# A change to a kernel

A Trainium2 kernel in Tile. Each change is traced through the code before it is run; then its result is given, and at the end why.

## The inputs

From the reference program:

~~~python
D_MODEL = 1024
BATCH = 1
SEQ = 512
DEPTH = 2
GRID_W = 64
CTX_LEN = 256
EPS = 1e-6
N_MIXERS = 3
POOL_SLOT, ATTN_SLOT, SGU_SLOT = 0, 1, 2
N_POOL_LAYERS = len(range(POOL_SLOT, DEPTH, N_MIXERS))
N_ATTN_LAYERS = len(range(ATTN_SLOT, DEPTH, N_MIXERS))
N_SGU_LAYERS = len(range(SGU_SLOT, DEPTH, N_MIXERS))
CTX_LAST_READER = max([i for i in range(DEPTH) if i % N_MIXERS == ATTN_SLOT], default=-1)
POOL_WINDOWS = (2, 4, 8, 16)
POOL_GROUPS = len(POOL_WINDOWS)
POOL_CH = D_MODEL // POOL_GROUPS
HEAD_DIM = 64
N_Q_HEADS = D_MODEL // HEAD_DIM
N_KV_HEADS = 4
Q_PER_KV = N_Q_HEADS // N_KV_HEADS
Q_DIM = N_Q_HEADS * HEAD_DIM
KV_DIM = N_KV_HEADS * HEAD_DIM
QKV_DIM = Q_DIM + 2 * KV_DIM
ROPE_THETA = 10000.0
ROPE_AXIS_DIM = HEAD_DIM // 2
Q_BLOCK = 128
CHUNK = 128
SGU_WIDTH = D_MODEL
SGU_CH = 128
SGU_GROUPS = SGU_WIDTH // SGU_CH
N_EXPERT_GROUPS = 4
EXPERTS_PER_GROUP = 4
N_EXPERTS = N_EXPERT_GROUPS * EXPERTS_PER_GROUP
TOPK_IN_GROUP = 2
D_EXPERT = 256
def setup_inputs(seed=0):
    out = dict(first_inputs(seed))
    for name, value in second_inputs(seed + 1).items():
        if name != "x":
            out[name + "_2"] = value
    return out
def setup_inputs(seed=0):
    import zlib
    import numpy as np
    out = dict(_drawn_inputs(seed))
    spreads = {}
    factors = {'norm1_g': 4.539,
     'pool_ls': 3.415,
     'attn_qg': 8.0,
     'attn_kg': 8.0,
     'moe_brg': 20.754,
     'moe_bre': 37.401,
     'norm2_g': 6.733,
     'pool_b': 3.188,
     'ffn_conv_b_2': 20.933,
     'norm_gains_2': 4.614}
    for name, (base, spread) in spreads.items():
        noise = np.random.default_rng([zlib.crc32(name.encode()), seed]).standard_normal(out[name].shape)
        drawn = base * np.exp(spread * noise) if base else spread * noise
        out[name] = __import__('jax').numpy.asarray(drawn.astype(out[name].dtype))
    for name, factor in factors.items():
        out[name] = (out[name] * factor).astype(out[name].dtype)
    return out
~~~

## The kernel

This version passes the check below. Parts that the changes do not touch are left out, as marked.

~~~python
import math
import numpy as np
import concourse.bass as bass
import concourse.mybir as mybir
from concourse.masks import make_identity
F32 = mybir.dt.float32
F32R = mybir.dt.float32r
F16 = mybir.dt.float16
BF16 = mybir.dt.bfloat16
I32 = mybir.dt.int32
AF = mybir.ActivationFunctionType
ALU = mybir.AluOpType
# ... lines 13 to 16 left out
T = 512
TC = 256
# ... lines 19 to 42 left out
def build(tc, A, out, stop=None, dbg=None):
    nc = tc.nc
    V, S, G, PE = nc.vector, nc.scalar, nc.gpsimd, nc.tensor
# ... lines 46 to 96 left out
        n = nm("sm")
        return smp.tile(shape, dt, tag=tag or n, name=n)
    def gsm(shape, dt=F32, tag=None):
        n = nm("g")
        return ph.g.tile(shape, dt, tag=tag or n, name=n)
    mm = PE.matmul
    def bc(ap, shape):
        return ap.to_broadcast(shape)
    ident = const.tile([128, 128], F32, name="ident")
    make_identity(nc, ident)
    vec = const.tile([128, NVEC], F32, name="vec")
    S.dma_start(vec, A["vec"])
    zero1 = const.tile([128, 1], F32, name="zero1")
    V.memset(zero1, 0.0)
    zero8 = const.tile([128, 8], F32, name="zero8")
    V.memset(zero8, 0.0)
    ones = const.tile([128, 1], F32, name="ones")
    V.memset(ones, 1.0)
    ones128 = const.tile([128, 128], F32, name="ones128")
    V.memset(ones128, 1.0)
    def vc(name, i=0, n=1):
        o = _VEC[name] + i
        return vec[:, o : o + n]
    def dump(name, ap):
        if dbg is not None and name in dbg:
            nc.sync.dma_start(dbg[name], ap)
    x = pers.tile([128, NCH, T], F32, name="x")
    for h in range(2):
        nc.sync.dma_start(x[:, 4 * h : 4 * h + 4, :], A["xT"][:, 4 * h : 4 * h + 4, :])
    def transpose(dst, src, idt=None):
        return PE.transpose(dst, src, ident if idt is None else idt)
    epst = const.tile([128, 1], F32, name="epst")
    V.memset(epst, EPS)
    rends = []
    def rstd_from(ss, scale, shape, tag, o=None):
        wide_ = shape[1] > 32
        def tmp(sfx):
            return t2(n=shape[1]) if wide_ else sm(shape, tag=tag + sfx)
        r = tmp("_r")
        sq = S.activation(r, ss, AF.Sqrt, scale=scale, bias=epst)
        y = tmp("_y")
        V.reciprocal(y, r)
        q = tmp("_q")
        V.scalar_tensor_tensor(q, y, -0.5, y, op0=ALU.mult, op1=ALU.mult)
        V.tensor_scalar(r, ss, scale, EPS, op0=ALU.mult, op1=ALU.add)
        V.tensor_tensor(q, q, r, op=ALU.mult)
        if o is None:
            o = sm(shape, tag=tag + "_o")
        rends[:] = sq, V.scalar_tensor_tensor(o, q, 1.5, y, op0=ALU.add, op1=ALU.mult)
        return o
    def sqrt_table(after):
        with tc.issue_after(after.ins):
            S.activation(sm([128, 1], tag="tbl"), epst, AF.Sqrt)
    def bcast(r, n):
        ps = PS()
        for b in range(n // 128):
            transpose(ps[:, b * 128 : b * 128 + 128], r[:, b : b + 1].to_broadcast([128, 128]))
        return ps
    class SumSq:
        def __init__(self, n, engs=(G, V), last=False):
            self.n, self.engs, self.acc, self.k, self.last = n, engs, {}, 0, last
        def add(self, ap):
            i = self.k % len(self.engs) if not self.last or self.k < NCH - 1 else len(self.engs)
            self.k += 1
            if i not in self.acc:
                self.acc[i] = t2()
                sq = S.activation(self.acc[i][:, : self.n], ap, AF.Square)
            else:
                q = t2()
                sq = S.activation(q[:, : self.n], ap, AF.Square)
                self.engs[i].tensor_tensor(self.acc[i][:, : self.n], self.acc[i][:, : self.n], q[:, : self.n], op=ALU.add)
            return sq
        def compact(self, tag):
            nb, na = self.n // 128, len(self.acc)
            ps = PS()
            for i in range(na):
                for b in range(nb):
                    mm(ps[:, b : b + 1], self.acc[i][:, b * 128 : b * 128 + 128], ones,
                       start=(i == 0 and b == 0), stop=(i == na - 1 and b == nb - 1))
            return rstd_from(ps[:, :nb], 1.0 / D, [128, nb], tag)
    class PairSq:
        def __init__(self, last=False):
            self.acc, self.k, self.last = ([], []), [0, 0], last
        def add(self, hf, ap, eng=G):
            acc = self.acc[hf]
            self.k[hf] += 1
            q = t2()
            ends = {"S": S.activation(q.rearrange("p (c t) -> p c t", c=2), ap, AF.Square)}
            a, b = q[:, 0:256], q[:, 256:512]
            if self.last and self.k[hf] == 4:
                acc += [a, b]
            elif not acc:
                ends[eng] = eng.tensor_tensor(a, a, b, op=ALU.add)
                acc.append(a)
            else:
                for v in (a, b):
                    ends[eng] = eng.tensor_tensor(acc[0], acc[0], v, op=ALU.add)
            return ends
        def compact(self, tag, hfs=(0, 1)):
            ps = PS()
            todo = [(2 * n + b, a[:, 128 * b : 128 * b + 128])
                    for n, hf in enumerate(hfs) for a in self.acc[hf] for b in range(2)]
            for n, (o, a) in enumerate(todo):
                mm(ps[:, o : o + 1], a, ones, start=n == 0, stop=n == len(todo) - 1)
            w = 2 * len(hfs)
            return rstd_from(ps[:, :w], 1.0 / D, [128, w], tag)
    def u4(dt=F32):
        return rawp.tile([128, 1024], dt, tag="raw", name=nm("raw"))
    nsplit = [0]
    gates = []
    def l4(dt=F32):
        return lop.tile([128, 1024], dt, tag="lo", name=nm("lo"))
    def split_w(raw, eng=None):
        hi = hip.tile([128, 1024], F32R, tag="hi", name=nm("hi"))
        lo = l4(F32R)
        if eng is None:
            eng = G if nsplit[0] % 4 == 3 else V
            nsplit[0] += 1
        with contextlib.ExitStack() as st:
            for g in gates.pop(0) if gates else ():
                st.enter_context(tc.issue_after(g.ins))
            S.copy(hi, raw)
            eng.tensor_tensor(lo, raw, hi, op=ALU.subtract)
        return hi, lo
    nraw = [0]
    last_load = [None]
    hold = []
    ring = []
    def load_raw(src, n=2048):
        us = []
        for o in range(0, n, 1024):
            k = nraw[0] % (NRAW + 2 * len(ring))
            nraw[0] += 1
            if k < NRAW:
                raw = u4()
            else:
                k -= NRAW
                raw = ring[k // 2][:, k % 2 * 1024 : k % 2 * 1024 + 1024]
            d = nc.sync.dma_start(raw, src[:, o : o + 1024])
            if hold:
                tc.add_manual_dep(d.ins, hold.pop().ins.name, mybir.DependencyInfo(
                    mybir.DependencyClass.Sync, mybir.DependencyReason.DATA), reason="after the fetch")
            last_load[0] = tc.keep_in_program_order(d)
            us.append(raw)
        return us
    class Stream:
        def __init__(self, l, ads):
            self.seq, self.got, self.ads = [], {}, ads
            half_ = lambda u: slice(2048 * u, 2048 * u + 2048)
            for e in ("a", "b", "c") + tuple(range(NEXP + 1)):
                if e in range(NEXP):
                    self.seq += [(("gu", e, u), A["mgu"][l, e, :, half_(u)]) for u in range(2)]
                if e in range(1, NEXP + 1):
                    self.seq.append((("dn", e - 1), A["mdn"][l, e - 1]))
                for l_, nb in ads.get(e, ()):
                    self.seq += [(("ad", l_, nb, u), A["wmod"][l_, nb, :, half_(u)]) for u in range(2)]
        def more(self, n):
            for k, src in self.seq[:n]:
                self.got[k] = load_raw(src)
            del self.seq[:n]
        def take(self, k):
            return self.got.pop(k)
        def side(self, k):
            for b in self.ads.get(k, ()):
                adaln_mm(*b, self)
            for b in self.ads.get(k, ()):
                adaln_end(*b)
    def mm3(ps, ahi, alo, bhi, blo, start, stop):
        mm(ps, ahi, bhi, start=start, stop=False)
        mm(ps, ahi, blo, start=False, stop=False)
        return mm(ps, alo, bhi, start=False, stop=stop)
    cs = const.tile([128, NCH, 32], F32, name="cs")
    V.memset(cs, 0.0)
    S.activation(cs[:, :, 0], vc("c", 0, 8), AF.Silu)
# ... lines 271 to 278 left out
    def adaln_mm(l, nb, st=None, got=None):
        ps = PS()
        if not st and got is None:
# ... lines 282 to 312 left out
    ring.append(ph.rawx.tile([128, 2048], F32, tag="raw", name="rawx"))
    ring.extend(s8() for _ in range(5))
# ... lines 315 to 319 left out
    def wide():
# ... lines 321 to 324 left out
    def stats(r):
        xr, n, _ = rows[r]
        ss = SumSq(n)
        for c in range(NCH):
            ss.add(xr[:, c, :])
        return ss
# ... lines 331 to 349 left out
    def pool_pre(r, g):
        xr, n, _ = rows[r]
        k, w = padded(n)
        hps[r, g] = []
        for j in range(2 // k):
            hp = wide()
            for o in range(k):
                G.memset(hp[:, o * (16 + n) : o * (16 + n) + 16], 0.0)
            G.memset(hp[:, w - 8 : w], 0.0)
# ... lines 359 to 364 left out
            hps[r, g].append(hp)
    def pool_win(r, g):
        xr, n, _ = rows[r]
# ... lines 368 to 370 left out
        for hp in hps.pop((r, g)):
            cur = wide()
# ... lines 373 to 378 left out
            if k == 1:
                ends = cur[:, 16 : 2 * n].rearrange("p (a b) -> p a b", a=2)[:, :, 0:8]
                cr = corr[:, g, :].rearrange("p (a b) -> p a b", a=2)
                V.tensor_tensor(ends, ends, cr, op=ALU.mult)
            else:
                for o in (0, 8):
                    ends = cv[:, :, o // 8 * (n - 8) : o // 8 * (n - 8) + 8]
                    V.tensor_tensor(ends, ends, bc(corr[:, g, None, o : o + 8], [128, k, 8]), op=ALU.mult)
# ... lines 387 to 391 left out
    def pool_back(r, g):
        xr, n, _ = rows[r]
# ... lines 394 to 407 left out
    G.iota(rowi_i, pattern=[[1, 128]], base=0, channel_multiplier=0)
    G.iota(coli_i, pattern=[[0, 1]], base=0, channel_multiplier=1)
# ... lines 410 to 412 left out
    V.tensor_scalar(tri, rowi, coli, None, op0=ALU.is_gt)
# ... lines 414 to 427 left out
    def moe_start(l, segs, cap):
# ... lines 429 to 431 left out
        for xr, n, r in segs:
# ... lines 433 to 435 left out
            st.segs.append(q)
# ... lines 437 to 444 left out
        st.trs, st.ends, st.wgu = [], None, {}
# ... lines 446 to 450 left out
    def moe_chunk(st, i, c):
        q = st.segs[i]
        if q.psl is None:
            q.psl = PS()
            q.hts = [s8() for _ in range(NCH * q.n // 2048)]
# ... lines 456 to 488 left out
    def moe_close(st, i):
# ... lines 490 to 504 left out
        dgs = t2() if st.direct else wide()
# ... lines 506 to 509 left out
        V.tensor_tensor(lg, lg, bc(q.cst, [128, nb, 20]), op=ALU.add)
        def tr(b):
            pts = []
            def first_():
                for h_ in range(2):
# ... lines 515 to 517 left out
                    pts.append(pt)
            def second():
# ... lines 520 to 523 left out
                (G if len(st.segs) > 1 else S).dma_start(st.h2d[(q.tb0 + b) * 128 : (q.tb0 + b) * 128 + 128, :], ht)
            return first_, second
        def tr_pe(b):
            pts = []
            def first_():
                for h_ in range(2):
# ... lines 530 to 533 left out
                    pts.append(pt)
            def second():
# ... lines 536 to 542 left out
                st.ht.append(ht)
# ... lines 544 to 550 left out
    def moe_weights(st, wst, e, eng, us=(0, 1)):
        for u in us:
            raw = wst.take(("gu", e, u))
            st.wgu[e, u] = [split_w(r, eng=eng) for r in raw]
            wst.more(1)
    def moe_run(st, wst):
# ... lines 557 to 581 left out
        V.scalar_tensor_tensor(e2, oh1, NEG, e4, op0=ALU.mult, op1=ALU.add)
# ... lines 583 to 615 left out
        V.reduce_sum(nob, nobc, axis=AX.X)
        inc = gsm([128, 16], tag="inc")
        V.tensor_tensor_scan(inc, nob, zero1.to_broadcast([128, 16]), 0.0, op0=ALU.add, op1=ALU.add)
        ovb = gsm([128, 16], tag="ovb")
        V.tensor_tensor(ovb, inc, nob, op=ALU.subtract)
        V.scalar_tensor_tensor(ovb, ovb, float(cap), ebn[cap], op0=ALU.mult, op1=ALU.add)
# ... lines 622 to 626 left out
        V.tensor_tensor(sl, sl, pos, op=ALU.add)
# ... lines 628 to 630 left out
        V.reduce_sum(slf, pm, axis=AX.X)
# ... lines 632 to 640 left out
        V.reduce_sum(blk, ge, axis=AX.X)
# ... lines 642 to 709 left out
        def gather_rows(dst, col, src=h2d):
            return G.indirect_dma_start(out=dst, out_offset=None, in_=src[:, :],
# ... lines 712 to 716 left out
        def rows_t(e):
            xx = s8r()
            src = xg.pop(e) if e in xg else None
            for h_ in range(2):
                pt = PS()
                for c in range(4):
                    cc = 4 * h_ + c
                    if src is None:
# ... lines 725 to 757 left out
        def down(e):
# ... lines 759 to 761 left out
            for k in range(2):
                hi, lo = split_w(raw[k], eng=V)
# ... lines 764 to 776 left out
            for nb_ in range(2):
                hi, lo = (ye[e][0:cap, 1024 * i + 512 * nb_ : 1024 * i + 512 * nb_ + 512] for i in range(2))
                st.ends = (S.activation(hi, py[nb_][0:cap, :], AF.Copy, scale=w),
                           V.scalar_tensor_tensor(lo, py[nb_][0:cap, :], w, hi, op0=ALU.mult, op1=ALU.subtract))
        ye, ysum = {}, {}
        def fetch(q):
            ys = []
            for b in range(q.nb):
# ... lines 785 to 787 left out
                ys.append(y)
# ... lines 789 to 799 left out
            if q is segs[0]:
                hold[:] = [g_]
            return sums
        def onehots(q, dt=F32R):
            q.P, q.acc = [], {}
            for k in range(NLAST):
# ... lines 806 to 809 left out
                q.P.append(p_)
        def accumulate(q, c):
            q.acc[c] = ps = PS()
# ... lines 813 to 827 left out
        for e in range(NEXP + 1):
# ... lines 829 to 849 left out
            if e < NEXP:
                ends = st.ends
            wst.side(e)
        sums(ends, range(3))
# ... lines 854 to 910 left out
        sums(st.ends, range(3, 4))
        def finish(i, ss, chunk=None):
# ... lines 913 to 915 left out
            def step(c):
                if c not in q.acc:
                    accumulate(q, c)
                ps = q.acc.pop(c)
# ... lines 920 to 926 left out
                sq = ss.add(xs)
# ... lines 928 to 969 left out
    sss.append(stats(1))
# ... lines 971 to 1023 left out
    class Slabs:
        def __init__(self, nch, n=T):
# ... lines 1026 to 1028 left out
            self.h = [s8r() for _ in range(nt)]
            self.l = [s8r() for _ in range(nt)]
# ... lines 1031 to 1039 left out
    def norm_split(r, ss):
        xr, n, _ = rows[r]
        rbp = bcast(ss.compact(f"n1_{r}"), n)
        if r == 0:
            gates.extend([tuple(rends)] * 2)
# ... lines 1045 to 1047 left out
        for c in range(NCH):
# ... lines 1049 to 1052 left out
            if r == 0 and c == 1:
                gates.extend([(hs["end_s"], hs["end"])] * 2)
# ... lines 1055 to 1059 left out
    ss = SumSq(T, (V,))
    for f in fin(0, ss):
# ... lines 1062 to 1066 left out
    hx = norm_split(0, ss)
    def ctx_steps():
        sums((hs["end_s"], hs["end"]))
        ss = SumSq(TC, (V,))
        steps = fin(1, ss)
# ... lines 1072 to 1076 left out
        hs[1] = norm_split(1, ss)
# ... lines 1078 to 1087 left out
    def units(kc):
        o, k = [], 0
        while k < kc:
            o.append((k, min(4, kc - k)))
# ... lines 1092 to 1095 left out
    class Pre:
        def __init__(self, src, sizes):
            self.src, self.sizes, self.units = src, sizes, []
        def load(self):
            o = 0
            for n in self.sizes:
                self.units.append((load_raw(self.src[:, o : o + n], n), []))
                o += n
            self.todo = [(raw, got, s_) for (raw, got), n in zip(self.units, self.sizes) for s_ in range(n // 1024)]
        def __call__(self, eng=None):
            if self.src is None:
# ... lines 1107 to 1109 left out
            if self.todo:
                raw, got, s_ = self.todo.pop(0)
                got.append(split_w(raw[s_], eng=eng))
# ... lines 1113 to 1115 left out
    def halves_fm(wsrc, nb, kc, rhs, consume, first, pre, m):
        banks = [PS() for _ in range(4)]
        parts = []
        for k0, nk in units(kc):
            for s_, (hi, lo) in enumerate(unit(wsrc(nb)[:, k0 * 512 : (k0 + nk) * 512], nk * 512, pre)):
                for kk in range(2):
                    parts.append((k0 + 2 * s_ + kk, hi, lo, kk * 512))
        for hf in range(2):
# ... lines 1124 to 1137 left out
            for f in range(4):
                for part in parts[-2:]:
                    one(f, part)
                if hf == 1:
                    if f == 0 and first is not None:
                        first()
                    consume(nb, f, banks[f])
    def gemm_fm(wsrc, blocks, kc, rhs, consume, n=T, fill=nothing, first=None, pre=None, after=None):
# ... lines 1146 to 1150 left out
        for nb in blocks:
            banks = [None] * 4
            for ui, (k0, nk) in enumerate(us):
                parts = []
                for s_, (hi, lo) in enumerate(unit(wsrc(nb)[:, k0 * 512 : (k0 + nk) * 512], nk * 512, pre)):
                    for kk in range(2):
                        parts.append((k0 + 2 * s_ + kk, hi, lo, kk * 512))
                def one(f, part):
                    k, hi, lo, o = part
                    if banks[f] is None:
# ... lines 1161 to 1164 left out
                if ui == len(us) - 1:
                    for f in range(4):
                        for part in parts:
                            one(f, part)
                        if first is not None:
# ... lines 1170 to 1178 left out
    def gemm_8(wsrc, kc, rhs, consume):
        banks = [PS() for _ in range(8)]
# ... lines 1181 to 1201 left out
    def finish_h(banks, kc, parts, m, nf, j0):
# ... lines 1203 to 1227 left out
        if m.nxt is None:
# ... lines 1229 to 1231 left out
    def gemm_8h(wsrc, kc, rhs, m):
        banks = [[PS() for _ in range(4)] for _ in range(2)]
# ... lines 1234 to 1245 left out
    def gemm_4h(wsrc, rhs, m, fill):
        for nb in range(2):
            banks = [[PS() for _ in range(2)] for _ in range(2)]
            last = []
            for ui, (k0, nk) in enumerate(units(8)):
                parts = []
                for s_, (hi, lo) in enumerate(unit(wsrc(nb)[:, k0 * 512 : (k0 + nk) * 512], nk * 512, None)):
                    for kk in range(2):
                        k = k0 + 2 * s_ + kk
                        parts.append((k, hi, lo) + rhs(k) + (kk * 512,))
                if nb:
                    last += parts
                elif ui == 0:
# ... lines 1259 to 1272 left out
    def gemm_tm(wsrc, blocks, kc, lhs, ntb, consume, fill=nothing, first=None, then=None, pre=None):
        us = units(kc)
        for nb in blocks:
            banks = [PS() for _ in range(ntb)]
            kept = []
            for ui, (k0, nk) in enumerate(us):
                parts = []
                for s_, (hi, lo) in enumerate(unit(wsrc(nb)[:, k0 * 512 : (k0 + nk) * 512], nk * 512, pre)):
                    for kk in range(2):
                        parts.append((k0 + 2 * s_ + kk, hi, lo, kk * 512))
# ... lines 1283 to 1288 left out
                if last:
                    for tb in range(ntb):
                        for part in parts:
                            one(tb, part)
                        if first is not None:
# ... lines 1294 to 1302 left out
            if then:
                lhs2, ntb2, consume2 = then
                banks2 = [PS() for _ in range(ntb2)]
# ... lines 1306 to 1336 left out
    def head_norm(ps, nh, rs=None, eng=V):
        w = nh * 64
        if rs is None:
            rs = head_rstd(ps, nh)
        qn = t2()
        eng.tensor_tensor(qn[:, :w].rearrange("p (h e) -> p h e", e=64), ps[:, :w].rearrange("p (h e) -> p h e", e=64),
                          bc(rs.rearrange("p (h o) -> p h o", o=1), [128, nh, 64]), op=ALU.mult)
        return qn
    def apply_rope(dst, qn, nh, j, tb, eng=V):
        w = nh * 64
        ra = t2()
        eng.tensor_tensor(ra[:, :w].rearrange("p (h e) -> p h e", e=64), qn[:, :w].rearrange("p (h e) -> p h e", e=64),
                          bc(rt.c[:, j, tb : tb + 1, :], [128, nh, 64]), op=ALU.mult)
        rb_ = t2()
        for hf in range(2):
# ... lines 1352 to 1354 left out
            eng.tensor_tensor(dst_, src, bc(tbl, [128, nh, 2, 16]), op=ALU.mult)
        G.tensor_tensor(dst, ra[:, :w], rb_[:, :w], op=ALU.add)
# ... lines 1357 to 1367 left out
    def q_rest(nb, tb, src, rs, eng):
        qn = head_norm(src, 8, rs, eng)
        qr = t2()
        apply_rope(qr, qn, 8, 0, tb, eng)
# ... lines 1372 to 1374 left out
        lastg[:] = [G.tensor_tensor(q4[:, :, 64:128], qv, q4[:, :, 0:64], op=ALU.subtract)]
# ... lines 1376 to 1386 left out
    def k_stack(kvh):
# ... lines 1388 to 1391 left out
        G.tensor_copy(kv4[:, :, 64:128], kv4[:, :, 0:64])
        G.tensor_tensor(kv4[:, :, 128:192], ksrc, kv4[:, :, 0:64], op=ALU.subtract)
        lastg[:] = [G.memset(kv4[:, :, 192:256].bitcast(F32), 0.0)]
# ... lines 1395 to 1405 left out
    qst = [s8r() for _ in range(4)]
# ... lines 1407 to 1440 left out
    def maxima(t):
# ... lines 1442 to 1447 left out
        st_[t].append(nmx)
# ... lines 1449 to 1458 left out
    def p_trans(t):
# ... lines 1460 to 1462 left out
        for half, nk in ((0, 4), (1, 2)):
# ... lines 1464 to 1467 left out
            pts.append(pt)
# ... lines 1469 to 1475 left out
    def pv(t):
# ... lines 1477 to 1502 left out
        V.tensor_tensor(och(c), po_.pop(c), rdb, op=ALU.mult)
# ... lines 1504 to 1514 left out
    def adaln_rows(j):
        w = adraw.pop(j)
        G.tensor_tensor(w, w, crow, op=ALU.mult)
# ... lines 1518 to 1524 left out
    for t in range(NT_ + LV + 3):
# ... lines 1526 to 1540 left out
        if 0 <= u < NT_ and u % 2:
            pv(u - 1)
            if u % 8 == 7:
                norm_a(u // 8)
        if u >= 8 and u % 8 == 1:
            norm_b(u // 8 - 1)
        if t < NT_:
            if t % 8 in (3, 5) and t < 56:
                q_trans(2 * (t // 8) + 2 + t % 8 // 5)
            kv, w = divmod(t, 16)
            if kv < 3 and w == 5:
                k_stack(kv + 1)
            if kv < 3 and w in (8, 9, 11):
                k_trans(kv + 1, {8: 0, 9: 1, 11: 2}[w])
            for j in [j for j in range(32) if adt[j] == t]:
                with tc.issue_after(gate_[t].ins), tc.issue_after(lastg[0].ins):
                    adaln_rows(j)
            if t < 28 and t % 7 == 3:
                q_rest(1, t // 7, *qlater[t // 7], G)
    phg.close()
    phs.close()
    phs.enter_context(phase(rawx=2, g=1))
    ring.extend(ph.rawx.tile([128, 2048], F32, tag="raw", name=nm("rawx")) for _ in range(2))
    mst = moe_start(1, rows[:1], 96)
    moe_shift(mst, 0)
    moe_shift_rows(mst, 0)
    ring.extend(s8() for _ in range(5))
    g1 = shift(1, 2, 0)
    def wo_out(c, ps):
        V.scalar_tensor_tensor(x[:, c, :], ps, g1[:, c : c + 1], x[:, c, :], op0=ALU.mult, op1=ALU.add)
        moe_chunk(mst, 0, c)
    def split_to(src):
        ph_, pl_ = t2r(), t2r()
        S.copy(ph_, src)
        V.tensor_tensor(pl_, src, ph_, op=ALU.subtract)
        return ph_, pl_
    gemm_8(A["wo"], 8, lambda k: split_to(och(k)), wo_out)
    if stop == "attn":
        dump("xa1", x)
        phs.close()
        es.close()
        return
    def gains(i, j, c):
        return vc("gains", 32 * i + 8 * j + c)
    def split_x(c, h, i, j):
        S.activation(h.hi(c), x[:, c, :], AF.Copy, scale=gains(i, j, c))
        V.scalar_tensor_tensor(h.lo(c), x[:, c, :], gains(i, j, c), h.hi(c), op0=ALU.mult, op1=ALU.subtract)
    wst = Stream(1, {})
    wst.more(9)
    moe_weights(mst, wst, 0, G, (0,))
    moe_close(mst, 0)
    for a in mst.trs:
        a[0]()
    fin, _ = moe_run(mst, wst)
    h = Slabs(NCH)
    ss = SumSq(T, (G,))
    pre = Pre(A["sbqkv"][4], [2048, 2048])
    pre.load()
    for c, f in enumerate(fin(0, ss, lambda c: split_x(c, h, 0, 0))):
        f()
        if c % 2:
            pre()
    phs.close()
    dump("xb1", x)
    if stop == "moe1":
        es.close()
        return
    def token_factor(ss, tag):
        rs = ss.compact(tag)
        rbp = bcast(rs, T)
        rb_ = smp.tile([128, T], F32, tag="rb4", name=nm("rbs"))
        S.copy(rb_, rbp)
        return rs, rb_
    class Mout:
        def __init__(self, i, j, nxt, pre=nothing):
            self.i, self.j, self.nxt, self.pre = i, j, nxt, pre
            self.t = [s8(), s8()]
            self.ss = PairSq(last=True)
            self.todo, self.ends = [], {}
        def pair(self, j, hf):
            return self.t[hf][:, 512 * j : 512 * j + 512].rearrange("p (c t) -> p c t", c=2)
        def take(self, j, hf, ps):
            pv = ps.rearrange("p (c t) -> p c t", c=2)
            ends = self.ss.add(hf, pv, V if hf == 0 or self.nxt is None else G)
            g_ = vc("gains", 32 * self.i + 8 * self.j + 2 * j, 2)
            def gain():
                if last and j > 1:
                    for c in range(2):
                        S.activation(self.pair(j, hf)[:, c], pv[:, c], AF.Copy, scale=g_[:, c : c + 1])
                else:
                    V.tensor_tensor(self.pair(j, hf), pv, bc(g_[:, :, None], [128, 2, 256]), op=ALU.mult)
            last = hf and self.nxt is None
            if not last:
                return gain()
            self.todo.append(gain)
            self.ends.update(ends)
        def sums(self, hf):
            with contextlib.ExitStack() as st:
                for f in self.todo:
                    if f is self.todo[0]:
                        for e in self.ends.values():
                            st.enter_context(tc.issue_after(e.ins))
                    f()
            self.rs = self.ss.compact("sw", (hf,))
        def spread(self, hf):
            self.rb = PS()
            for b in range(2):
                last = transpose(self.rb[:, b * 128 : b * 128 + 128], self.rs[:, b : b + 1].to_broadcast([128, 128]))
            return last
        def update(self, hf):
            ts = slice(256 * hf, 256 * hf + 256)
            if hf == 0 and self.nxt:
                self.h = Slabs(NCH)
                self.ss2 = PairSq()
            xp = lambda j: x[:, 2 * j : 2 * j + 2, ts]
            for j in range(4):
                mv, xs = self.pair(j, hf), xp(j)
                V.tensor_tensor(mv, mv, bc(self.rb[:, None, 0:256], [128, 2, 256]), op=ALU.mult)
                (G if j in X_POOL else V).tensor_tensor(xs, xs, mv, op=ALU.add)
                if self.nxt is None:
                    nc.sync.dma_start(out[:, 2 * j : 2 * j + 2, ts], xs)
                    continue
                for c in (2 * j, 2 * j + 1):
                    g_ = gains(*self.nxt, c)
                    S.activation(self.h.hi(c)[:, ts], x[:, c, ts], AF.Copy, scale=g_)
                    V.scalar_tensor_tensor(self.h.lo(c)[:, ts], x[:, c, ts], g_, self.h.hi(c)[:, ts],
                                           op0=ALU.mult, op1=ALU.subtract)
            def late():
                for j in range(4):
                    if self.nxt:
                        self.ss2.add(hf, xp(j))
            return late
    def conv_ffn(i, m, nxt, w):
        tf = {}
        def first():
            tf["b"] = token_factor(m0.ss2, "ff")[1]
        prod = [s8() for _ in range(6)]
        def pch(k):
            return prod[k // 4][:, (k % 4) * 512 : (k % 4) * 512 + 512]
        gate = {}
        def conv(ch, ps):
            w = lambda t_: vc("conv_w", 132 * i + 44 * t_ + ch)
            hh = t2()
            V.tensor_tensor(hh[:, 0:T], ps, tf["b"], op=ALU.mult)
            a = t2()
            S.activation(a[:, 0:T], hh[:, 0:T], AF.Identity, scale=w(2), bias=vc("conv_b", 44 * i + ch))
            V.scalar_tensor_tensor(a[:, 1:T], hh[:, 0 : T - 1], w(1), a[:, 1:T], op0=ALU.mult, op1=ALU.add)
            V.scalar_tensor_tensor(a[:, 2:T], hh[:, 0 : T - 2], w(0), a[:, 2:T], op0=ALU.mult, op1=ALU.add)
            return a
        def take(nb, f, ps):
            ch = _ff_chunk(nb, f)
            a = conv(ch, ps)
            if f < 2:
                S.activation(a[:, 0:T], a[:, 0:T], AF.Silu)
                gate[f] = a
            else:
                V.tensor_tensor(pch(2 * nb + f - 2), gate[f - 2][:, 0:T], a[:, 0:T], op=ALU.mult)
        m0 = m
        def rhs(k):
            if k in ahead:
                return ahead.pop(k)
            if k == NFF - 4:
                end.extend([s8r(), s8r()])
            if k >= NFF - 4:
                ph_, pl_ = (e[:, (k - NFF + 4) * 512 : (k - NFF + 4) * 512 + 512] for e in end)
            else:
                ph_, pl_ = t2r(), t2r()
            S.copy(ph_, pch(k))
            V.tensor_tensor(pl_, pch(k), ph_, op=ALU.subtract)
            return ph_, pl_
        up = lambda nb: A["up"][i, nb]
        gemm_fm(up, range(10), 8, m.h, take, first=first, pre=m.pre, after=m)
        ahead = {}
        end = []
        for k in range(2):
            ahead[k] = rhs(k)
        gemm_fm(up, range(10, 11), 8, m.h, take)
        m = Mout(i, 3, nxt, Pre(w, [2048, 2048]))
        gemm_8h(A["down"][i], NFF, rhs, m)
        return m
    ph2 = contextlib.ExitStack()
    ph2.enter_context(phase(t2x=10, g=1))
    tf = {}
    def first():
        tf["c"], tf["b"] = token_factor(ss, "sb")
    vS = [s8(), s8()]
    def v_out(nb, tb, ps):
        S.activation(vS[tb // 2][:, (tb % 2) * 1024 + (nb - 4) * 512 : (tb % 2) * 1024 + (nb - 4) * 512 + 512], ps,
                     AF.Copy, scale=tf["c"][:, tb : tb + 1])
    hl = lambda k, tb: (h.hi(k)[:, tb * 128 : tb * 128 + 128], h.lo(k)[:, tb * 128 : tb * 128 + 128])
    qk, on = {}, {}
    def qk_out(qd, f, ps):
        if f == 0:
            qk[qd] = s8()
        V.tensor_tensor(qk[qd][:, f * 512 : f * 512 + 512], ps, tf["b"], op=ALU.mult)
    def och(c):
        return on[c // 4][:, (c % 4) * 512 : (c % 4) * 512 + 512]
    tiles = []
    for pl in range(2):
        for hh in range(2):
            tiles.append([((pl, hh), 3, 0)])
            tiles.append([((pl, hh), 2, 0), ((pl, hh), 0, 384)])
    for hh in range(2):
        tiles.append([((0, hh), 1, 0), ((1, hh), 1, 256)])
    order = [(0, 2), (1, 3), (8, 9), (4, 6), (5, 7)]
    tsegs = [(0, 0, 0, 0), (1, 0, 1, 0), (1, 0, 3, 384), (2, 0, 2, 0), (2, 1, 2, 256),
             (3, 1, 0, 0), (4, 1, 1, 0), (4, 1, 3, 384)]
    aloc, tloc = {}, {}
    def sb_front(qd, both):
        if both[0] == 0 and qd % 2 == 0:
            on[qd // 2] = s8()
        pzs = [PS(), PS()]
        for parts in zip(*(tiles[ti] for ti in both)):
            for pz, ((pl, hh), qb, o) in zip(pzs, parts):
                pp = slice(64 * hh, 64 * hh + 64)
                n = (qb + 1) * 128
                qq = qk[qd][pp, pl * 512 + qb * 128 : pl * 512 + qb * 128 + 128]
                kk = qk[qd][pp, 1024 + pl * 512 : 1024 + pl * 512 + n]
                mm(pz[:, o : o + n], qq, kk, start=True, stop=True)
        for ti, pz in zip(both, pzs):
            sb_weights(qd, ti, pz)
    def sb_weights(qd, ti, pz):
        s1 = ph.t2x.tile([128, 516], F32, tag="t2x", name=nm("s1"))[:, 0:512] if ti < 6 else t2()
        s2 = t2()
        S.activation(s1, pz, AF.Sigmoid, scale=-0.125)
        S.activation(s2, pz, AF.Sigmoid, scale=0.125)
        sc = t2(n=516)
        for si, (hd, qb, o) in enumerate(tiles[ti]):
            n = (qb + 1) * 128
            dg = slice(o + qb * 128, o + qb * 128 + 128)
            for tl, fv in ((s1, 1.0), (s2, 0.0)):
                G.affine_select(out=tl[:, dg], in_=tl[:, dg], pattern=[[-1, 128]], compare_op=ALU.is_gt,
                                fill=fv, base=0, channel_multiplier=1)
            so = o + si
            G.memset(sc[:, so + n : so + n + 1], 1.0)
            V.tensor_tensor_scan(sc[:, so : so + n][:, ::-1], s1[:, o : o + n][:, ::-1], zero1.to_broadcast([128, n]), 1.0,
                                 op0=ALU.mult, op1=ALU.add)
            V.tensor_tensor(s1[:, o : o + n], s2[:, o : o + n], sc[:, so + 1 : so + 1 + n], op=ALU.mult)
            aloc[qd, hd, qb] = (s1, o)
    def sb_trans(qd, pl, ti):
        pt = PS()
        at = t2()
        for _, hh, kb, o in [s_ for s_ in tsegs if s_[0] == ti]:
            for qb in range(kb, 4):
                a_, ao = aloc[qd, (pl, hh), qb]
                transpose(pt[:, o + (qb - kb) * 128 : o + (qb - kb) * 128 + 128],
                          a_[:, ao + kb * 128 : ao + kb * 128 + 128])
            tloc[qd, pl, hh, kb] = (at, o)
        (S.copy if ti % 2 else V.tensor_copy)(at, pt)
    def sb_values(qd, pl):
        po = PS()
        pr = 2 * qd + pl
        for kb in range(4):
            n = 512 - kb * 128
            for hh in range(2):
                at, o = tloc.pop((qd, pl, hh, kb))
                hd = 2 * pr + hh
                vt = vS[kb // 2][:, (kb % 2) * 1024 + hd * 64 : (kb % 2) * 1024 + hd * 64 + 64]
                mm(po[64 * hh : 64 * hh + 64, kb * 128 : 512], vt, at[:, o : o + n],
                   start=(kb == 0), stop=(kb == 3), tile_position=(0, 64 * hh))
        S.copy(och(pr), po)
    work = [[] for _ in range(4 * 10 + 9)]
    for qd in range(4):
        for j, both in enumerate(order):
            work[10 * qd + 2 * j].append(lambda qd=qd, both=both: sb_front(qd, both))
        for pl in range(2):
            j = 10 * qd + 7 + 6 * pl
            for ti in range(5):
                work[j + ti].append(lambda qd=qd, pl=pl, ti=ti: sb_trans(qd, pl, ti))
            work[j + 5].append(lambda qd=qd, pl=pl: sb_values(qd, pl))
    steps = [lambda w=w: [f() for f in w] for w in work]
    def feed_to(n, per):
        def f():
            for _ in range(per):
                if len(work) - len(steps) < n:
                    steps.pop(0)()
        return f
    relb = const.tile([33, 24], F32, name="relb")
    V.memset(relb, NEG)
    S.dma_start(relb[0:32, :], A["relb"])
    ohs = [t2() for _ in range(3)]
    for g in range(3):
        S.dma_start(ohs[g][0:33, 0:384], A["oh"][:, g, :])
    gemm_tm(lambda nb: A["sbqkv"][nb], range(4, 6), 8, hl, 4, v_out, first=first, pre=pre)
    bvd = drp.tile([24, 384], F32, name="bvd")
    for g in range(3):
        pb_ = PS()
        mm(pb_[0:8, 0:384], relb[:, 8 * g : 8 * g + 8], ohs[g][0:33, 0:384], start=True, stop=True)
        bv = t2()
        S.copy(bv[0:8, 0:384], pb_[0:8, 0:384])
        S.dma_start(bvd[8 * g : 8 * g + 8, :], bv[0:8, 0:384])
    for qd in range(4):
        fl = feed_to(10 * qd, 2) if qd else nothing
        gemm_fm(lambda nb: A["sbqkv"][nb], [qd], 8, h, qk_out, fill=fl)
        fl()
    cache = {}
    m = Mout(0, 1, (0, 2), Pre(A["up"][0, 0], [2048, 2048]))
    rest = feed_to(len(work), 5)
    def wo_rhs(c):
        if c not in cache:
            if c >= 4:
                while steps:
                    rest()
            if c % 4 == 0:
                cache["s", c // 4] = s8r(), s8r()
            cache[c] = tuple(t_[:, c % 4 * 512 : c % 4 * 512 + 512] for t_ in cache["s", c // 4])
            S.copy(cache[c][0], och(c))
            V.tensor_tensor(cache[c][1], och(c), cache[c][0], op=ALU.subtract)
        return cache[c]
    gemm_4h(lambda nb: A["sbo"][nb], wo_rhs, m, rest)
    cache.clear()
    m = conv_ffn(0, m, (1, 0), A["dilqkv"][0])
    h = m.h
    if stop == "ffn0":
        ph2.close()
        es.close()
        return
    tf = {}
    m0 = m
    def first():
        tf["c"], tf["b"] = token_factor(m0.ss2, "dl")
    def diag(g, n):
        per = 512 // n
        bt = []
        for i in range(8 // per):
            b = ph.t2x.tile([128, 516], F32, tag="t2x", name=nm("bt"))
            src = bass.AP(tensor=bvd.tensor, offset=bvd.offset + (8 * g + per * i) * 384,
                          ap=[[1, 128], [384, per], [1, n]])
            S.dma_start(b[:, 0:512].rearrange("p (h j) -> p h j", h=per), src)
            bt += [b[:, n * j : n * j + n] for j in range(per)]
        return bt
    def byres(ap):
        return ap.rearrange("p (l r) -> p r l", r=4)
    def res(ap):
        return ap.rearrange("p (r l) -> p r l", r=4)
    grp = {}
    def dil_qk(g, fill=nothing, hook=None, after=None):
        q = grp[g] = K()
        pv, sh = (lambda ap: ap, lambda ap: ap) if g == 0 else (byres, res)
        q.q = s8()
        q.k = s8()
        def qk_out(nb, f, ps):
            dst = (q.q if nb < 3 else q.k)[:, f * 512 : f * 512 + 512]
            V.tensor_tensor(sh(dst), pv(ps), pv(tf["b"]), op=ALU.mult)
        gemm_fm(lambda nb: A["dilqkv"][nb], [g, 3 + g], 8, h, qk_out, first=hook, fill=fill, pre=after and after.pre, after=after)
    def dil_v(g, fill=nothing):
        q = grp[g]
        q.v = s8()
        def v_out(nb, tb, ps):
            S.activation(q.v[:, tb * 512 : tb * 512 + 512], ps, AF.Copy,
                         scale=tf["c" if g == 0 else "p"][:, tb : tb + 1])
        def hl(k, tb):
            if g == 0:
# ... lines 1894 to 1896 left out
    def dil_steps(g, back=0):
# ... lines 1898 to 1907 left out
        def scores(pr, ti):
# ... lines 1909 to 1917 left out
            nq = sum(n == n0 for _, _, n in tl)
            for hh in range(2):
# ... lines 1920 to 1931 left out
                sts.setdefault(hd, []).append(st)
# ... lines 1933 to 1940 left out
        def trans(hd):
            ats[hd] = []
            for ti, (tl, st) in enumerate(zip(tiles, sts.pop(hd))):
# ... lines 1944 to 1948 left out
                ats[hd].append(st)
# ... lines 1950 to 1964 left out
        steps = [[] for _ in range(10 + nt + back)]
        for pr in range(4):
            o = 2 * pr + nt + 1
            steps[o + 2 + back].append(lambda pr=pr: values(pr))
            for hh in range(2):
                steps[o + hh].append(lambda hd=2 * pr + hh: trans(hd))
            for ti in range(nt):
                steps[2 * pr + ti].append(lambda pr=pr, ti=ti: scores(pr, ti))
        return [lambda w=w: [f() for f in w] for w in steps]
    class Feed:
# ... lines 1975 to 1977 left out
        def __call__(self):
            if self.skip:
                self.skip -= 1
            elif self.steps:
# ... lines 1982 to 2014 left out
    for g in range(3):
# ... lines 2016 to 2024 left out
        wg.append(f_)
# ... lines 2026 to 2028 left out
        V.tensor_tensor(wg[g], wg[g], rds, op=ALU.mult)
    oS = Slabs(4)
    ots = {}
    def comb_a(c):
        ots[c] = []
        for g in range(3):
# ... lines 2035 to 2042 left out
            ots[c].append(wx)
    def comb_b(c):
        a, b_, d = ots.pop(c)
        G.tensor_tensor(a, a, b_, op=ALU.add)
        V.tensor_tensor(a, a, d, op=ALU.add)
        S.copy(byres(oS.hi(c)), res(a))
        V.tensor_tensor(byres(oS.lo(c)), res(a), byres(oS.hi(c)), op=ALU.subtract)
# ... lines 2050 to 2143 left out
~~~

## The check

Each version is built for the chip and then run in the instruction-level simulator with its race detector on. The run must end, and the outputs must be finite and agree with the reference within bounds. A version can fail by a data race, a semaphore race, a deadlock, NaN or inf, wrong values, a read of memory that it has not written, or a refusal by the build. The simulator fills memory that was never written with NaN and refuses most reads of bytes that still belong to an earlier tile. Tile gives a tile its slot at its first write; tiles of one tag take their slots in the order in which the code first writes them, while other ready work may be reordered; a deadlock over slots is found when the kernel is built. The race detector takes semaphore waits and drains, with what follows from them, as order. Queue order serves between TensorE's matmuls and transposes, except in the row-tile case below; on another engine it does not order a compute instruction's write after an earlier compute instruction's read, whatever the distance. It also counts as data races, when nothing orders them, two engines on one PSUM bank and 32-partition quadrant, reads included; two matmuls from different row tiles of one tiling mode into one bank and quadrant; and two Pool instructions in which different Q7 cores both read or both write the same 16 partitions, the cores being counted from each operand's start partition. A wait on an engine's compute instruction covers its earlier compute instructions. Most reads of SBUF or PSUM bytes last written under another tensor's name are refused, padding included.

## Change 1, to the kernel above

~~~diff
--- before.py
+++ after.py
@@ -1799,15 +1799,15 @@
                 mm(po[64 * hh : 64 * hh + 64, kb * 128 : 512], vt, at[:, o : o + n],
                    start=(kb == 0), stop=(kb == 3), tile_position=(0, 64 * hh))
         S.copy(och(pr), po)
-    work = [[] for _ in range(4 * 10 + 9)]
+    work = [[] for _ in range(4 * 10 + 11)]
     for qd in range(4):
         for j, both in enumerate(order):
             work[10 * qd + 2 * j].append(lambda qd=qd, both=both: sb_front(qd, both))
         for pl in range(2):
-            j = 10 * qd + 7 + 6 * pl
+            j = 10 * qd + 8 + 6 * pl
             for ti in range(5):
                 work[j + ti].append(lambda qd=qd, pl=pl, ti=ti: sb_trans(qd, pl, ti))
-            work[j + 5].append(lambda qd=qd, pl=pl: sb_values(qd, pl))
+            work[j + 6].append(lambda qd=qd, pl=pl: sb_values(qd, pl))
     steps = [lambda w=w: [f() for f in w] for w in work]
     def feed_to(n, per):
         def f():
~~~

### Trace

1. The diff has one hunk in the work table.
   - `work` grows from 4*10+9 = 49 lists to 51.
   - `j = 10 * qd + 7 + 6 * pl` becomes `10 * qd + 8 + 6 * pl`, so every `sb_trans` moves one list later. It touches PS banks, `t2` tiles `at`, and reads of `s1` in `t2x`/`t2`.
   - `work[j + 5]` becomes `work[j + 6]`, so every `sb_values` moves two lists later. It touches `po`, `vS`, and writes of `och(pr)`, which is `on[pr // 4]`.

2. Index range. The largest index is qd=3, pl=1: j = 30+8+6 = 44, transposes at 44 to 48, values at 50. The length of 51 covers it. `steps.pop(0)` stays guarded by `len(work) - len(steps) < n`. This closes.

3. Does each transpose still follow its fronts? Fronts stand at 10qd+0, 2, 4, 6, 8. For pl=0, tiles 0 to 3, 8 and 9 are done by 10qd+4, and transposes run at +8 to +12. For pl=1, tiles 4 to 7 are done by +8, and transposes start at +14. Values run at +14 and +20, after all five transposes. List 10qd+14 holds both values(pl 0) and trans(pl 1, 0); the keys of `tloc` differ by `pl`. This closes.

4. Does `t2x=10` still suffice? Each qd allocates six tiles there. Allocation 10 (qd 1, tile 4, list 16) needs qd 0 tile 0, last read by `ti` 2 at list 10. Allocation 11 (list 18) needs tile 2, last read at list 12. Allocations 14 and 15 (list 22) need qd 0 tiles 4 and 5, last read at list 16. Each release precedes its reuse in program order.

5. Do longer-lived `at` tiles overfill `t2`? Its count is in left-out lines, so old and new peaks are compared. Old peak, list 16: three older `s1`, four `at`, `s1` of tiles 8 and 9, plus tile 6's `s1`, `s2`, `sc`, making 12. New at list 16: three, three, two, plus three, making 11. At list 22 (qd 1's +12): four `s1`, five `at`, two temporaries, making 11. The peak does not rise.

6. Who reads `och`, and when? `wo_rhs(c)` does `S.copy(cache[c][0], och(c))`; only for `c >= 4` does it first run `while steps: rest()`. So `och(0..3)`, meaning pr = 2*qd+pl for qd 0 and 1, must be written by lists run before `gemm_4h` asks for them.

7. Which lists have run by then? The loop uses `feed_to(10 * qd, 2)`. For qd=1 the cap is 10 lists, for qd=2 it is 20, and for qd=3 it is 30. At most lists 0 to 29 are issued by its end. The old values list for qd=1, pl=1 was 10+7+6+5 = 28, within the cap. The new one is 10+8+6+6 = 30, the first list beyond it. The others, (0,0) at 14, (0,1) at 20 and (1,0) at 24, are inside.

8. Could list 30 run between that loop and the read? After the loop come `Mout(...)`, `rest = feed_to(len(work), 5)` and `gemm_4h(..., wo_rhs, m, rest)`. `rest` is only built there. In `gemm_4h`, for nb=0, ui=0, the unit is (0, 4). The printed loop runs `parts.append((k, hi, lo) + rhs(k) + (kk * 512,))` for k = 0, 1, 2, 3 directly after `parts = []`. No `fill()` stands before it, and none of these k reaches the `c >= 4` drain. The left-out lines 1259 to 1272 come after this append loop on the first trip.

9. What does `wo_rhs(3)` read? `och(3)` is `on[0][:, 1536:2048]`. `on[0] = s8()` is made by `sb_front` at list 0, and columns 0 to 1535 were written by pr 0, 1 and 2. Columns 1536 to 2047 are written only by `S.copy(och(3), po)` in `sb_values(1, 1)`, at list 30. The S copy and the V subtract for c=3 are therefore traced before the write. Dependencies follow program order, so the later write waits for these reads rather than supplying them. `cache[3]` keeps the bad pair for nb=1 too.

10. Weighing. Indices, tile order and slot pressure hold. The read of `och(3)` before its only write is fixed by program order, so it happens on every schedule. Those bytes in an `s8` slot were not written under this tile: they are earlier-tile data or NaN fill. The read itself is met before any wrong output could be compared, so the forecast is a refused or unwritten read.

Verdict before the run: it reads memory that it has not written, or goes out of bounds (chance of passing: 3 in 100).

### Result

The version read memory that it had not written, or went out of bounds.

~~~text
RuntimeError: Attempt to read data for sbuf tensor s82270_9679 (id: 1637) accessed memory that's potentially conflicting with
  - s82125_8830 (line 77, 
~~~

## Trying a fix

Steps 7 to 9 found it: the refused tensor s82270_9679 (id 1637) is likely `on[0]`, read through `och(3)`. The conflicting s82125_8830, with its line 77, is an earlier tile; there the message is cut. `wo_rhs(3)` must first issue list 30.

~~~diff
--- before.py
+++ after.py
@@ -1839,4 +1839,6 @@
     def wo_rhs(c):
         if c not in cache:
+            if c == 3:
+                feed_to(31, 31)()
             if c >= 4:
                 while steps:
~~~

`feed_to(31, 31)()` stops after list 30, so `sb_values(1, 1)` writes `och(3)` before its copy. List 30 also runs `sb_front(3, (0, 2))`, whose `qk[3]` is complete and which creates no `on` tile. The 20 lists left still drain before `och(4)`. New risk lies in bank or `t2` slots around the left-out fills of `gemm_4h`; the counts traced give no higher peak, so a pass is likely. Chance of passing: 88 in 100.

The patched version passed the check.

The pass bears out the cause: issuing list 30 before `och(3)` is copied suffices, and the later offsets stay. The patch cures the fault on code order; it was not run on a chip. Given up is freedom to run list 30 among later fills. The literal 31 is tied to the offsets, so it must grow if that values list moves later. `och(0)` to `och(2)` still lean on the feeding loop, whose fill calls are left out.

## Why change 1 failed

The deciding rule is program order: a later write is no producer for an earlier read, so Tile makes it wait for that read. Before the change, the last values list for `on[0]` was 28, inside the feeding loop's cap; nothing else covered `och(3)`, as the drain starts at `c >= 4`. A chip would be harmed too, since that order gives stale data to the output projection (not run).

The trace in hindsight. The forecast of the change was right. Steps 6 to 9 decided it, and they hold: the cap, the write beyond it, and a read that the drain does not cover.

Step 5 rests on the left-out buffer count of `t2` and so compares peaks. Step 7 gives only an upper bound, because the places that call `fill` are left out, and step 8 leaves the body of `unit` unseen.

The result settles step 10's "earlier-tile data or NaN fill": the message names an earlier tile. The failing run got past the build, so the slot doubts of steps 4 and 5 brought no deadlock. The patched version keeps the later offsets and passes, so the longer-lived tiles fit there as well.

To carry over. When work is moved later in a table drained in capped portions, recompute the list index of each producer and compare it with the cap in force where its output is first read. Here the consumer forced the drain only for `c >= 4`, so the first four chunks depended on what the feeding loop had issued, which the cap bounds from above.
